# A change to a kernel

A Trainium2 kernel in Tile. Each change is traced through the code before it is run; then its result is given, and at the end why.

## The inputs

From the reference program:

~~~python
D_MODEL = 1024
BATCH = 1
SEQ = 512
DEPTH = 2
CHUNK = 64
N_A_LAYERS = DEPTH // 2
N_B_LAYERS = DEPTH - N_A_LAYERS
HEAD_DIM = 64
N_MIX_HEADS = (3 * D_MODEL // 4) // HEAD_DIM
D_MIX = N_MIX_HEADS * HEAD_DIM
N_MEM_HEADS = 4
D_MEMQ = D_MODEL - D_MIX
N_MEM = 256
LORA_W = 64
LORA_A = 64
LORA_V = 32
LORA_G = 128
LN_X_EPS = 64e-5
RMS_EPS = 1e-6
LEFT_CHUNKS = 8
BAND = (LEFT_CHUNKS + 1) * CHUNK
PAD_LEN = LEFT_CHUNKS * CHUNK
REL_CLIP = 256
REL_TABLE = CHUNK + REL_CLIP
D_FF = 256 * ((8 * D_MODEL // 3 + 255) // 256)
CONV_W = 3
kernel_name = 'hybrid_rwkv7_chunkattn_yoco_mem'
~~~

## The kernel

This version passes the check below. Parts that the changes do not touch are left out, as marked.

~~~python
import math
from contextlib import ExitStack
import numpy as np
import concourse.bass as bass
import concourse.tile as tile
from concourse import mybir
from concourse._compat import with_exitstack
F32 = mybir.dt.float32
F32R = mybir.dt.float32r
AF = mybir.ActivationFunctionType
ALU = mybir.AluOpType
AX = mybir.AxisListType
I32 = mybir.dt.int32
PSUM = bass.MemoryType.PSUM
P = 128
S = 512
KD = 8
NPAIR = 6
NFF = 22
NMEM = 256
NCH = 8
RMS_EPS = 1e-6
LN_X_EPS = 64e-5
_VEC = [
# ... lines 25 to 29 left out
    ("cw0_0", 22), ("cw1_0", 22), ("cw2_0", 22), ("cb_0", 22),
    ("cw0_1", 22), ("cw1_1", 22), ("cw2_1", 22), ("cb_1", 22),
]
VOFF = {}
_o = 0
for _n, _c in _VEC:
    VOFF[_n] = (_o, _c)
    _o += _c
NVEC = _o
_CST = [("ident", 128), ("ones_d", 2), ("blk1", 128), ("blkc", 128), ("hs1", 2), ("hsm", 2),
        ("m1", 128), ("i64", 64), ("x0", 256)]
NCST0 = 130
COFF = {}
_o = 0
for _n, _c in _CST:
    COFF[_n] = (_o, _c)
    _o += _c
NCST = _o
def _constants():
    f = np.float32
    c = np.zeros((P, NCST), f)
    def put(name, a):
        o, n = COFF[name]
        c[:, o:o + n] = a
    i = np.arange(P)
    same = (i[:, None] // 64) == (i[None, :] // 64)
    put("ident", np.eye(P, dtype=f))
    put("ones_d", np.full((P, 2), 1.0 / 1024, f))
    put("blk1", same.astype(f))
    hs = ((i[:, None] // 64) == np.arange(2)[None, :]).astype(f)
    put("hs1", hs)
    put("hsm", hs / f(64))
    put("blkc", np.eye(P, dtype=f) - same.astype(f) / f(64))
    s = (i % 64)[:, None]
    t = np.arange(64)[None, :]
    put("m1", np.concatenate([(s < t), (s <= t)], axis=1).astype(f))
    put("i64", (s == t).astype(f))
    put("x0", (np.arange(32)[None, None, :] == 4 * np.arange(8)[None, :, None] + (i // 32)[:, None, None])
        .astype(f).reshape(P, 256))
    return c
def weave(gens, tc=None):
    live = [[g[0], float(g[1]), 0.0, 0.0, g[2] if len(g) > 2 else 0, None] for g in gens]
    now = 0.0
    while live:
        free = [e for e in live if e[5] is None or e[5]()]
        ready = [e for e in free if e[3] <= now]
        if not ready:
            now = min(e[3] for e in free)
            continue
        e = min(ready, key=lambda x: (x[1] <= 0, x[2] / (x[1] or 1.0)))
        e[5] = None
        try:
            with tc.high_priority(e[4]) if e[4] else ExitStack():
                y = next(e[0])
        except StopIteration:
            live.remove(e)
            continue
        if callable(y):
            e[5] = y
            continue
        cost, wait = y if isinstance(y, tuple) else (y, 0)
        now += cost
        e[2] += cost
        e[3] = now + wait
@with_exitstack
def trunk_kernel(ctx, tc, A, out):
    nc = tc.nc
    PE, V, SC, GP = nc.tensor, nc.vector, nc.scalar, nc.gpsimd
    cp = ctx.enter_context(tc.tile_pool(name="cp", bufs=1))
    wp = ctx.enter_context(tc.tile_pool(name="wp", bufs=3))
    dp = ctx.enter_context(tc.tile_pool(name="dp", bufs=1, space=bass.MemoryType.DRAM))
    banks = {}
    def open_banks(stack, **n):
        for k, b in n.items():
            banks[k] = stack.enter_context(tc.tile_pool(name="ps" + k, bufs=b, space=PSUM))
    open_banks(ctx, D=2)
    cst = cp.tile([P, NCST0], F32, name="cst")
    cs2 = []
    vec = cp.tile([P, NVEC], F32, name="vec")
    r1h = cp.tile([P, KD, S], F32R, name="r1h")
    r1l = cp.tile([P, KD, S], F32R, name="r1l")
    acc = cp.tile([P, S], F32, name="acc")
    rho = cp.tile([P, S], F32, name="rho")
    rc = cp.tile([P, 4], F32, name="rc")
    def C(name, lo=0, n=None):
        o, w = COFF[name]
        t, o = (cst, o) if o < NCST0 else (cs2[0], o - NCST0)
        return t[:, o + lo:o + lo + (w if n is None else n)]
    def Vc(name, i):
        return vec[:, VOFF[name][0] + i:VOFF[name][0] + i + 1]
    def ps_d(shape=(P, S)):
        return banks["D"].tile(list(shape), F32, name="psd", tag="psd")
    def ps_s(shape=(P, S)):
        return banks["S"].tile(list(shape), F32, name="pss", tag="pss")
    def ps_l(shape=(P, S)):
        return banks["L"].tile(list(shape), F32, name="psl", tag="psl")
    def ps_f(shape=(P, S)):
        return banks["F"].tile(list(shape), F32, name="psf", tag="psf")
    def ups():
        return ps_s((P, 8, 64))
    def open_tmp(stack, n):
        banks["tmp"] = stack.enter_context(tc.tile_pool(name="ep", bufs=n))
    def tmp(dt=F32, shape=(P, S)):
        return banks["tmp"].tile(list(shape), dt, name="tmp", tag="tmp")
    lo_on = [0]
    def split_w(raw, n, src=None):
        hi = wp.tile([P, 1024], F32R, name="whi", tag="whi")
        lo = wp.tile([P, 1024], F32R, name="wlo", tag="wlo")
        SC.copy(hi[:, :n], raw)
        if src is not None:
            SC.activation(lo[:, :n], raw, AF.Copy, scale=-1.0)
            GP.dma_start(lo[:, :n], src, accum_op=ALU.add)
        else:
            V.tensor_tensor(lo[:, :n], raw, hi[:, :n], op=ALU.subtract)
        return hi, lo
    def load_w(src, n=1024):
        raw = wp.tile([P, 1024], F32, name="wraw", tag="wraw", bufs=2)
        nc.sync.dma_start(raw[:, :n], src)
        return split_w(raw[:, :n], n, src if lo_on[0] else None)
    def mm3(ps, wh, wl, ah, al, start, stop):
        PE.matmul(ps, wh, ah, start=start, stop=False)
        PE.matmul(ps, wh, al, start=False, stop=False)
        PE.matmul(ps, wl, ah, start=False, stop=stop)
    K8 = list(range(8))
    def dense(ps, units, act, order=None, start=True, stop=True):
        ks = [(w, j, k) for w, kk in units for j, k in enumerate(kk)]
        if order is not None:
            ks = [next(q for q in ks if q[2] == k) for k in order]
        for n, ((wh, wl), j, k) in enumerate(ks):
            ah, al = act(k)
# ... lines 160 to 167 left out
    def run(g):
        for y in g:
            assert not callable(y) or y()
    def pair_of(h_, l_):
        return lambda k: (h_[:, k], l_[:, k])
    def split_to(h_, l_, src):
        SC.copy(h_, src)
        V.tensor_tensor(l_, src, h_, op=ALU.subtract)
    def rsqrt_small(pool, a, n):
        r = pool.tile([P, 8], F32, name="rsq", tag="rsq")
        q = pool.tile([P, 8], F32, name="rsq2", tag="rsq2")
        V.tensor_scalar(r[:, :n].bitcast(I32), a.bitcast(I32), -0.5, 1597463007.0, op0=ALU.mult, op1=ALU.add)
        for _ in range(3):
            V.tensor_tensor(q[:, :n], r[:, :n], r[:, :n], op=ALU.mult)
            V.scalar_tensor_tensor(q[:, :n], q[:, :n], -0.5, a, op0=ALU.mult, op1=ALU.mult)
            V.scalar_tensor_tensor(r[:, :n], q[:, :n], 1.5, r[:, :n], op0=ALU.add, op1=ALU.mult)
        return r
    def norm_tile(src, m, gain, h_, l_):
        sq = acc if m == 0 else tmp()
        SC.activation(sq[:], src, AF.Square)
        if m:
            V.tensor_tensor(acc[:], acc[:], sq[:], op=ALU.add)
        if gain is not None:
            scaled_split(src, m, gain, h_, l_)
    def scaled_split(src, m, gain, h_, l_):
        SC.activation(h_[:, m], src, AF.Copy, scale=Vc(gain, m))
        V.scalar_tensor_tensor(l_[:, m], src, Vc(gain, m), h_[:, m], op0=ALU.mult, op1=ALU.subtract)
    def norm_rho(acc_, rho_, n=4, rc_=None):
        run(norm_steps(acc_, rho_, n, rc_))
    def norm_steps(acc_, rho_, n=4, rc_=None):
        ps = ps_s()
        for t in range(n):
            PE.matmul(ps[:, 2 * t:2 * t + 2], acc_[:, t * P:(t + 1) * P], C("ones_d"), start=True, stop=True)
        a = cp.tile([P, 8], F32, name="rha", tag="rha")
        V.tensor_scalar(a[:, :n], ps[:, 0:2 * n:2], RMS_EPS, None, op0=ALU.add)
        r = rsqrt_small(cp, a[:, :n], n)
        if rc_ is not None:
            V.tensor_copy(rc_[:, :n], r[:, :n])
        yield 0
        bc = tmp()
        V.tensor_copy(bc[:, :n * P].rearrange("p (t c) -> p t c", c=P), r[:, :n].unsqueeze(2).to_broadcast([P, n, P]))
        pt = ps_s()
        for t in range(n):
            PE.transpose(pt[:, t * P:(t + 1) * P], bc[:, t * P:(t + 1) * P], C("ident"))
        SC.copy(rho_, pt[:, :n * P])
    def mem_attention(l, score, cost, dst, pr_tile, pt_tile):
        prs, pts = {}, {}
        def rows(f, hh):
            st = cp.tile([P, 16], F32, name="mst", tag="mst", bufs=2)
            for q2 in range(2):
                pp_ = prs[f, hh, q2] = pr_tile(hh, q2)
                ps = ps_s()
                for qq in range(2):
                    score(ps[:, qq * 256:(qq + 1) * 256], f, hh, slice((q2 * 2 + qq) * P, (q2 * 2 + qq + 1) * P))
                yield cost
                V.tensor_reduce(st[:, q2 * 2:q2 * 2 + 2], ps[:].rearrange("p (a b) -> p a b", a=2),
                                axis=AX.X, op=ALU.max, negate=True)
                for qq in range(2):
                    qt = q2 * 2 + qq
# ... lines 227 to 233 left out
        def turn(f, hh):
            for kt in range(2):
                ps = ps_s()
                for qt in range(4):
                    o = (qt % 2) * 256 + kt * P
                    PE.transpose(ps[:, qt * P:(qt + 1) * P], prs[f, hh, qt // 2][:, o:o + P], C("ident"))
                yield 430
                t_ = pts[f, hh, kt] = pt_tile(f, hh, kt)
                SC.copy(t_, ps[:])
        def values(f):
            pso = ps_s()
            for kt in range(2):
                for hh in range(2):
                    hs = slice(hh * 64, hh * 64 + 64)
                    PE.matmul(pso[hs, :], vm[l][:, kt, (f * 2 + hh) * 64:(f * 2 + hh + 1) * 64], pts[f, hh, kt],
                              start=kt == 0, stop=kt == 1)
            yield 1720
            dst(f, pso)
# ... lines 252 to 261 left out
    def mem_cost(score):
        return 2 * (2 * (2 * score + 2 * 430) + 1720)
    def out_ahead(l, act, order, n, pre):
        for m in range(n):
            w = load_w(A["w_out"][l, m])
            ps = ps_d()
            pre.append((w, ps))
            yield from dense(ps[:], [(w, K8)], act, order=order, stop=False)
# ... lines 270 to 283 left out
    SEVEN = [j for j in range(4, 18) if j % 3 != 0]
    HT = (slice(0, 256), slice(256, 512))
    def ffn(l, hp, ih, il, h_, l_, xT, after, last=None):
        f3h = hp.tile([P, NFF - 8, S], F32R, name="f3h")
        f3l = hp.tile([P, NFF - 8, S], F32R, name="f3l")
        xd = dp.tile([KD, P, S], F32, name="xd", tag="xd", bufs=2)
        act = pair_of(ih, il)
        def hid(j):
            return (h_[:, j], l_[:, j]) if j < 8 else (f3h[:, j - 8], f3l[:, j - 8])
        def low(k):
            return (f3h, f3l)[k // 2][:, 10 + 2 * (k % 2):12 + 2 * (k % 2)]
        def high(k):
            return xh[0][:, 2 * k:2 * k + 2]
        xh = []
        def B(r, c):
            return lambda k: (ih[:, 4 * r + k, HT[c]], il[:, 4 * r + k, HT[c]])
        def T(n):
            n -= 1
            return lambda k: (high(k)[:, n // 2, HT[n % 2]], low(k)[:, n // 2, HT[n % 2]])
        def sums(k):
            u, w = tmp(), tmp()
            for t_, q in ((u, k), (w, k + 4)):
                nc.sync.dma_start(t_[:], xd[q])
                SC.activation(t_[:], t_[:], AF.Copy, scale=Vc(f"ln2_{l}", q))
            t12, t34 = tmp(), tmp()
            V.tensor_tensor(t12[:, HT[0]], u[:, HT[1]], u[:, HT[0]], op=ALU.subtract)
            V.tensor_tensor(t34[:, HT[0]], w[:, HT[1]], u[:, HT[1]], op=ALU.subtract)
            V.tensor_tensor(t12[:, HT[1]], w[:, HT[1]], t12[:, HT[0]], op=ALU.subtract)
            V.tensor_tensor(t34[:, HT[1]], w[:, HT[0]], t12[:, HT[1]], op=ALU.subtract)
            for n, t_ in enumerate((t12, t34)):
                split_to(high(k)[:, n], low(k)[:, n], t_[:])
        def gated(j, g, v):
            c = tmp()
            SC.activation(c[:], g[:], AF.Identity, scale=Vc(f"cw2_{l}", j), bias=Vc(f"cb_{l}", j))
            V.scalar_tensor_tensor(c[:, 1:S], g[:, 0:S - 1], Vc(f"cw1_{l}", j), c[:, 1:S], op0=ALU.mult, op1=ALU.add)
            V.scalar_tensor_tensor(c[:, 2:S], g[:, 0:S - 2], Vc(f"cw0_{l}", j), c[:, 2:S], op0=ALU.mult, op1=ALU.add)
            SC.activation(c[:], c[:], AF.Gelu)
            V.tensor_tensor(c[:], v, c[:], op=ALU.mult)
            split_to(*hid(j), c[:])
        def eight(j):
# ... lines 324 to 335 left out
            gated(j, g, pv[:])
        def prod(ps, w, o, a, start=True):
            wh, wl = w
            for k in range(4):
                ws = slice(o + k * P, o + k * P + P)
                ah, al = a(k)
                PE.matmul(ps, wh[:, ws], ah, start=start and k == 0, stop=False, skip_group_check=not start)
                PE.matmul(ps, wh[:, ws], al, start=False, stop=False, skip_group_check=not start)
            for k in range(4):
                PE.matmul(ps, wl[:, o + k * P:o + k * P + P], a(k)[0], start=False, stop=k == 3,
                          skip_group_check=not start)
        def own(name, n):
            return tuple(hp.tile([P, n], F32R, name=name + q, tag=name + q) for q in "hl")
        def split2(w, raw):
            split_to(w[0][:], w[1][:], raw)
            return w
        def seven(j):
            rv = wp.tile([P, 1024], F32, name="wraw", tag="wraw", bufs=2)
            rg = hp.tile([P, 1024], F32, name="rg", tag="rg", bufs=2)
# ... lines 355 to 389 left out
        xh.append(mid.tile([P, KD, S], F32R, name="xh", tag="xT"))
        rest = None
        for j in range(NFF):
# ... lines 393 to 405 left out
            if j == SEVEN[-1] + 1:
                xT = mid.tile([P, KD, S], F32, name="xT", tag="xT")
# ... lines 408 to 424 left out
    HS = (top, bot)
    mid = ctx.enter_context(tc.tile_pool(name="mid", bufs=1))
    xT = mid.tile([P, KD, S], F32, name="xT", tag="xT")
# ... lines 428 to 431 left out
    open_banks(actx, S=4, L=2)
    open_tmp(actx, 6)
    lp = actx.enter_context(tc.tile_pool(name="lp", bufs=1))
    cs2.append(lp.tile([P, NCST - NCST0], F32, name="cs2"))
    kmT0 = lp.tile([P, 2, NMEM], F32, name="kmT0")
    vm0 = lp.tile([P, 2, 256], F32, name="vm0")
    vm = {0: vm0}
    kv1 = dp.tile([2, P, 2, 256], F32, name="kv1", tag="kv1")
    gsh = lp.tile([P, S], F32R, name="gsh")
    gsl = lp.tile([P, S], F32R, name="gsl")
    zw = lp.tile([P, S], F32R, name="zw")
    E = lp.tile([P, NCH, 65], F32, name="E")
    Tts = [lp.tile([P, NCH, 64], F32, name=f"Tt{n_}") for n_ in range(3)]
    om = lp.tile([P, 18], F32, name="om")
    blk1 = lp.tile([P, P], F32R, name="blk1")
    zs = lp.tile([P, S], F32R, name="zs")
    kneg = lp.tile([P, 6], F32, name="kneg")
    oka, kah = (lp.tile([P, 6], F32, name=n_) for n_ in ("oka", "kah"))
    aw0h = lp.tile([P, 12], F32, name="aw0h")
    kp = actx.enter_context(tc.tile_pool(name="kp", bufs=1))
    def kt_(name, shape=(P, S), bufs=None, dt=F32):
        if bufs is None:
            return kp.tile(list(shape), dt, name=name, tag=name)
        return kp.tile(list(shape), dt, name=name, tag=name, bufs=bufs)
    def flat(t, n):
        return t[:].rearrange("p a b c -> p (a b c)").rearrange("p (m s) -> p m s", m=n)
    def bc8(ap):
        return ap.unsqueeze(1).to_broadcast([P, 8, 64])
    def lora_load(idx):
        raw = wp.tile([P, 1024], F32, name="wraw", tag="wraw", bufs=2)
        nc.sync.dma_start(raw[:], A["lora"][idx])
        return raw
    nc.sync.dma_start(vec, A["vec"])
    xs = [kt_("Lr", (P, 32, 32))[:].rearrange("p a b -> p (a b)").rearrange("p (m s) -> p m s", m=2),
          kt_("MQ", (P, 8, 128))[:].rearrange("p a b -> p (a b)").rearrange("p (m s) -> p m s", m=2)]
    xs += [flat(kt_("AR", (P, NCH, 2, 64), bufs=2), 2) for _ in range(2)]
    lraw = []
    for q in range(4):
# ... lines 470 to 474 left out
    lraw.append(lora_load(1))
    memT = [flat(kt_("VT", (P, 3, NCH, 64), bufs=2), 6)[:, 0:4] for _ in range(2)]
    for u in range(2):
        nc.sync.dma_start(memT[u], A["memT"][:, 4 * u:4 * u + 4])
# ... lines 479 to 484 left out
    hact = pair_of(r1h, r1l)
    mh, ml = (flat(kt_("ML", (P, 2, NCH, 192), bufs=2), 12)[:, 0:8].bitcast(F32R) for _ in range(2))
    macc = kt_("W", (P, 8, 64))[:].rearrange("p c t -> p (c t)")
    mrc = lp.tile([P, 4], F32, name="mrc")
    def lora_split(idx, raw):
        w = split_w(raw[:], 1024)
        mraw = xT[:, 3 * idx:3 * idx + 2].rearrange("p m s -> p (m s)")
        r3 = raw[:].rearrange("p (k f) -> p k f", k=8)
        m3 = mraw.rearrange("p (k f) -> p k f", k=8)
        for nm, lo, hi_ in ([("mux_w", 0, 64), ("mux_a", 64, 128)] if idx == 0 else [("mux_g", 0, 128)]):
            o, n = VOFF[nm]
            V.tensor_tensor(m3[:, :, lo:hi_], r3[:, :, lo:hi_],
                            vec[:, o:o + 8].unsqueeze(2).to_broadcast([P, 8, hi_ - lo]), op=ALU.mult)
        return w, split_w(mraw, 1024)
    for m in range(KD):
        scaled_split(xs[m // 2][:, m % 2], m, "ln1_0", r1h, r1l)
        if m == 1:
            lw = lora_split(0, lraw[0])
    for m in range(KD):
        sq = acc if m == 0 else tmp()
        SC.activation(sq[:], xs[m // 2][:, m % 2], AF.Square)
        if m:
            V.tensor_tensor(acc[:], acc[:], sq[:], op=ALU.add)
    norm_rho(acc, rho[:])
    GP.memset(acc[:], 1.0)
    GP.memset(acc[:, 0:S:64], 0.0)
    V.tensor_copy(blk1[:], C("blk1"))
    o_ = VOFF["mu_r"][0]
    V.tensor_scalar(om[:], vec[:, o_:o_ + 18], -1.0, 1.0, op0=ALU.mult, op1=ALU.add)
    o_ = VOFF["k_k"][0]
    V.tensor_scalar(kneg[:], vec[:, o_:o_ + 6], -1.0, None, op0=ALU.mult)
    o_ = VOFF["k_a"][0]
    V.tensor_scalar(oka[:], vec[:, o_:o_ + 6], -0.5, 1.0, op0=ALU.mult, op1=ALU.add)
    V.tensor_scalar(kah[:], vec[:, o_:o_ + 6], 0.5, None, op0=ALU.mult)
    o_ = VOFF["a0"][0]
    V.tensor_scalar(aw0h[:], vec[:, o_:o_ + 12], 0.5, None, op0=ALU.mult)
    def lora_pair(idx, w, wm):
# ... lines 522 to 527 left out
        V.tensor_tensor(z[:], pa[:], rho[:], op=ALU.mult)
        V.tensor_tensor(z[:], z[:], b_[:], op=ALU.subtract)
        V.tensor_tensor(z[:, 1:S], z[:, 1:S], b_[:, 0:S - 1], op=ALU.add)
        if idx == 0:
            SC.activation(z[0:64, :], z[0:64, :], AF.Tanh)
            SC.copy(zw[0:64, :], z[0:64, :])
            SC.copy(zs[64:128, :], z[64:128, :])
            V.tensor_tensor(zw[64:128, :], z[0:64, :], zw[0:64, :], op=ALU.subtract)
            V.tensor_tensor(zs[0:64, :], z[64:128, :], zs[64:128, :], op=ALU.subtract)
        else:
            SC.activation(z[:], z[:], AF.Tanh, scale=0.5)
            V.tensor_scalar(z[:], z[:], 0.5, 0.5, op0=ALU.mult, op1=ALU.add)
            split_to(gsh[:], gsl[:], z[:])
    def mem_kv():
        norm = norm_steps(macc[:, :NMEM], macc[:, NMEM:], 2, mrc)
        yield next(norm)
        for l in range(2):
            km, vm_ = (kmT0, vm0) if l == 0 else (tmp(F32, (P, 2, 256)) for _ in range(2))
            for f in range(2):
                w = load_w(A["w_memk"][l, f])
# ... lines 548 to 552 left out
            for u in range(2):
                wh, wl = load_w(A["w_memv"][l, u])
                for j in range(4):
                    k = u * 4 + j
                    for t in range(2):
                        ws = slice(j * 256, (j + 1) * 256)
                        ts = slice(t * P, (t + 1) * P)
                        pt = ps[t][:, :256]
                        PE.matmul(pt, mh[:, k, ts], wh[:, ws], start=k == 0, stop=False)
                        PE.matmul(pt, ml[:, k, ts], wh[:, ws], start=False, stop=False)
                        PE.matmul(pt, mh[:, k, ts], wl[:, ws], start=False, stop=k == 7)
                    yield 650
            for t in range(2):
                SC.activation(vm_[:, t], ps[t][:, :256], AF.Copy, scale=mrc[:, t:t + 1])
            if l:
                nc.sync.dma_start(kv1[0], km)
                nc.sync.dma_start(kv1[1], vm_)
    MEMKV_COST = 2 * (16 * 648 + 8 * 650) + 600
    def c3(ap):
        return ap.rearrange("p (c t) -> p c t", c=NCH)
    I64 = COFF["i64"][0] - NCST0
    def head_rsqrt(sq, sel, fix, bank):
        ps = bank()
        for t in range(4):
            PE.matmul(ps[:, 2 * t:2 * t + 2], sq[:, t * P:(t + 1) * P], C(sel), start=True, stop=True)
        a = kt_("hra", (P, 8), bufs=2)
        fix(a[:], ps[:, 0:8])
        r = rsqrt_small(kp, a[:], 8)
        yield 700, 3000
        bc = tmp()
        V.tensor_copy(bc[:].rearrange("p (g c) -> p g c", c=64), r[:].unsqueeze(2).to_broadcast([P, 8, 64]))
        pt = bank()
        for t in range(4):
            PE.transpose(pt[:, t * P:(t + 1) * P], bc[:, t * P:(t + 1) * P], C("ident"))
        yield pt
    U = [(c, h, HS[h], HS[1 - h]) for c in range(NCH) for h in range(2)]
    MC = 16 * 80
    def prepare(i, T):
        if i > 1:
            lo_on[0] = 1
        T["w"] = load_w(A["wA"][i * 3 + 1])
        wa = kt_("wa", (P, 2, P))
        for h in range(2):
            nc.sync.dma_start(wa[HS[h]], A["wa2"][i].rearrange("p (a f) -> p a f", a=2))
        wah = kt_("wah", (P, 2, P), dt=F32R)
        wal = kt_("wal", (P, 2, P), dt=F32R)
        split_to(wah[:], wal[:], wa[:])
        pz = ps_s()
        pa = ps_s()
        PE.matmul(pz[:], wah[:, 0], zw[:], start=True, stop=False)
        PE.matmul(pa[:], wah[:, 1], zs[:], start=True, stop=False)
        PE.matmul(pz[:], wal[:, 0], zw[:], start=False, stop=True)
        PE.matmul(pa[:], wal[:, 1], zs[:], start=False, stop=True)
        yield 860
        sig = tmp()
# ... lines 608 to 611 left out
        def proj(j, nm, nxt):
            w = T.pop("w")
            if nm == "r":
                lo_on[0] = int(i > 0)
            if nxt is not None:
                T["w"] = load_w(A["wA"][i * 3 + nxt])
            ps = ps_d()
            yield from dense(ps[:], [(w, K8)], hact)
            p_ = tmp()
            V.tensor_tensor(p_[:], ps[:], rho[:], op=ALU.mult)
            d = vs[i % 2] if nm == "v" else kt_("krv", bufs=2)[:]
            SC.activation(d, p_[:], AF.Copy, scale=om[:, j * 6 + i:j * 6 + i + 1])
            V.scalar_tensor_tensor(d[:, 1:S], p_[:, 0:S - 1], Vc("mu_" + nm, i), d[:, 1:S], op0=ALU.mult, op1=ALU.add)
            T[nm] = d
        dE = kt_("dE", (P, NCH), bufs=3)
        Ei = kt_("Ei")
        KB = KBs[i % 2]
        AR = kt_("AR", (P, NCH, 2, 64), bufs=2)
        Tt = Tts[i % 3]
        bon = kt_("bon", bufs=3)
        kn = kt_("kn")
        kh = kt_("kh")
        def decay():
            cum = tmp()
            V.tensor_tensor_scan(cum[:], acc[:], sig[:], 0.0, op0=ALU.mult, op1=ALU.add)
            SC.activation(E[:, :, 1:65], c3(cum[:]), AF.Exp, scale=-math.exp(-0.5))
            SC.copy(dE[:], E[:, :, 64])
            SC.activation(Ei[:], cum[:], AF.Exp, scale=math.exp(-0.5))
            yield 0
        def keys():
            k = T["k"]
            SC.activation(kn[:], k, AF.Copy, scale=kneg[:, i:i + 1])
            sq = tmp()
            SC.activation(sq[:], kn[:], AF.Square)
            hr = head_rsqrt(sq, "hs1", lambda o, p: V.tensor_scalar(o, p, 1e-24, None, op0=ALU.max), ps_s)
            yield next(hr)
            pr_ = next(hr)
            V.tensor_tensor(kn[:], kn[:], pr_[:], op=ALU.mult)
            V.tensor_tensor(AR[:, :, 0, :], c3(kn[:]), E[:, :, 0:64], op=ALU.mult)
            b = tmp()
            V.scalar_tensor_tensor(b[:], th[:], 1.0, kn[:], op0=ALU.add, op1=ALU.mult)
            V.scalar_tensor_tensor(KB[:, :, 1, :], c3(b[:]), -0.5, c3(Ei[:]), op0=ALU.mult, op1=ALU.mult)
            f = tmp()
            SC.activation(f[:], th[:], AF.Identity, scale=kah[:, i:i + 1], bias=oka[:, i:i + 1])
            V.tensor_tensor(kh[:], k, f[:], op=ALU.mult)
            V.tensor_tensor(KB[:, :, 0, :], c3(kh[:]), c3(Ei[:]), op=ALU.mult)
            yield 430
            psl = ups()
            for c, h, ap, vp in U:
                PE.matmul(psl[ap, c], AR[ap, c, 0], KB[ap, c, 1], start=True, stop=True)
            Lc = kt_("Lc", (P, NCH, 32))
            d1 = dp.tile([4, NCH, 32, 32], F32, name="d1", tag="d1", bufs=2)
            for u in range(4):
                rw = slice(u * 32, u * 32 + 32)
                SC.copy(Lc[rw], psl[rw, :, u % 2 * 32:u % 2 * 32 + 32])
                nc.sync.dma_start(d1[u].rearrange("c i s -> i c s"), Lc[rw])
            SC.copy(KB[:, :, 2, :], KB[:, :, 0, :])
            Lr = kt_("Lr", (P, 32, 32))
            for g in range(4):
                nc.sync.dma_start(Lr[g * 32:g * 32 + 32], d1[:].rearrange("u c i s -> (u c) i s"))
            X = kt_("Xs", (P, 8, 32))
            V.tensor_copy(X[:].rearrange("p m i -> p (m i)"), C("x0"))
            for q in range(31):
                k, n = q // 4 + 1, 31 - q
                L1 = Lr[:, q + 1:, q:q + 1]
                if k <= 2:
                    for m in range(k):
                        V.scalar_tensor_tensor(X[:, m, q + 1:], L1[:, :, 0], X[:, m, q:q + 1], X[:, m, q + 1:],
                                               op0=ALU.mult, op1=ALU.add)
                    continue
                u = kt_("Xu", (P, 80))
                uv = u[:, 0:k * n].rearrange("p (m i) -> p m i", i=n)
                V.tensor_tensor(uv, L1.rearrange("p i o -> p o i").to_broadcast([P, k, n]),
                                X[:, 0:k, q:q + 1].to_broadcast([P, k, n]), op=ALU.mult)
                V.tensor_tensor(X[:, 0:k, q + 1:], X[:, 0:k, q + 1:], uv, op=ALU.add)
            d2 = dp.tile([4, NCH, 8, 4, 32], F32, name="d2", tag="d2", bufs=2)
            for g in range(4):
                nc.sync.dma_start(d2[:, :, :, g, :].rearrange("u c m i -> (u c) m i"), X[g * 32:g * 32 + 32])
            for u in range(4):
                rw = slice(u * 32, u * 32 + 32)
                nc.sync.dma_start(Tt[rw, :, u % 2 * 32:u % 2 * 32 + 32], d2[u].rearrange("c m g i -> (m g) c i"))
            yield MC
        def bonus():
# ... lines 695 to 698 left out
            rkh, rkl = tmp(F32R), tmp(F32R)
            split_to(rkh[:], rkl[:], rk[:])
            yield 0
            pb = ps_s()
            PE.matmul(pb[:], blk1[:], rkh[:], start=True, stop=False)
            PE.matmul(pb[:], blk1[:], rkl[:], start=False, stop=True)
            T["pb"] = pb
            yield 430
        kk, bo = keys(), bonus()
        at = {1: decay(), 7: kk, 8: kk, 10: kk, 12: bo}
        for n, y in enumerate(chain(proj(1, "k", 0), proj(0, "r", 2), proj(2, "v", None))):
            yield y
            if n + 1 in at:
                y = next(at[n + 1])
                if y:
                    yield y
        yield 0, 1500
        yield next(bo)
        V.tensor_tensor(bon[:], T["pb"][:], T["v"], op=ALU.mult)
        T.update(KB=KB, AR=AR, dE=dE, bon=bon, Tt=Tt)
    PREP_COST = 24 * 648 + 860 + 700 + 430 + MC + 430
    def front(i, T):
        v, KB, AR, Tt = c3(T["v"]), T["KB"], T["AR"], T["Tt"]
        ML = kt_("ML", (P, 2, NCH, 192), bufs=2)
        for c4 in range(2):
            ps = [ps_s((P, 4, 128)) for _ in range(2)]
            for c in range(4):
                cc = c4 * 4 + c
                for h in range(2):
                    PE.matmul(ps[h][:, c], KB[HS[h], cc, 1 - h:3 - h].rearrange("p s t -> p (s t)"),
                              AR[HS[h], cc].rearrange("p s t -> p (s t)"), start=True, stop=True)
            for h in range(2):
                V.tensor_tensor(ML[:, h, c4 * 4:c4 * 4 + 4, 0:128], ps[h][:],
                                C("m1").unsqueeze(1).to_broadcast([P, 4, 128]), op=ALU.mult)
            yield 1000
        Rq = kt_("Rq", (P, 8, 64), bufs=2)
        SC.copy(Rq[:], AR[:, :, 1, :])
        VT = kt_("VT", (P, 3, NCH, 64), bufs=2)
        def rows_kb():
            ps = [ups(), ups()]
            for c in range(8):
                for h in range(2):
                    PE.transpose(ps[h][:, c], KB[HS[h], c, 1 - h:3 - h].rearrange("p s t -> p (s t)"),
                                 cs2[0][HS[h], I64:I64 + 64])
            for h in range(2):
                SC.copy(ML[:, h, :, 128:192], ps[h][:])
        def rows_av():
            ps = [ups(), ups()]
            for c in range(8):
                for h in range(2):
                    PE.matmul(ps[h][HS[h], c], AR[HS[h], c, 0], cs2[0][HS[h], I64:I64 + 64], start=True, stop=True)
                for h in range(2):
                    PE.matmul(ps[h][HS[1 - h], c], v[HS[h], c], C("blkc", h * 64, 64)[HS[h]], start=True, stop=True)
            for h in range(2):
                SC.copy(VT[:, h], ps[h][:])
# ... lines 754 to 758 left out
    FRONT_COST = 2 * 1000 + 1000 + 800
    def own_tiles():
        return (kt_("W", (P, 8, 64)), kt_("MQ", (P, 8, 128)), kt_("X", (P, 8, 32)), kt_("Tl", (P, NCH, 32)),
                kt_("g2h", (P, P), dt=F32R), kt_("g2l", (P, P), dt=F32R), ps_l)
    def other_tiles():
        ar = kt_("AR", (P, NCH, 2, 64), bufs=2)[:].rearrange("p c s t -> p (c s t)")
        part = lambda o, n: ar[:, o:o + 8 * n].rearrange("p (c t) -> p c t", c=8)
        mq = kt_("Lr", (P, 32, 32))[:].rearrange("p a b -> p (a b)").rearrange("p (c t) -> p c t", c=8)
        g = kt_("Xs", (P, 2, P), dt=F32R)
        return part(0, 64), mq, part(512, 32), part(768, 32), g[:, 0], g[:, 1], ps_d
    def back(i, T, dst, tiles=own_tiles, go=None):
        Rq, dE, bon, ML, VT, Tt = (T[n] for n in ("Rq", "dE", "bon", "ML", "VT", "Tt"))
        W, MQ, X5, Tl, g2h, g2l, bank = tiles()
        g2 = tmp(F32, (P, P)) if go is not None else kt_("g2", (P, P))
        nc.sync.dma_start(g2, A["g2"][i])
        split_to(g2h[:], g2l[:], g2[:])
        for lo in (slice(0, 32), slice(64, 96)):
            V.transpose(Tl[lo], Tt[lo, :, 0:32])
        ps = ups()
        for c, h, ap, vp in U:
            lo, hi_ = slice(h * 64, h * 64 + 32), slice(h * 64 + 32, h * 64 + 64)
            PE.matmul(ps[hi_, c, 0:32], ML[lo, h, c, 32:64], Tl[lo, c], start=True, stop=True,
                      tile_position=(h * 64, h * 64 + 32))
        for h in range(2):
            hi_ = slice(h * 64 + 32, h * 64 + 64)
            SC.copy(X5[hi_], ps[hi_, :, 0:32])
        yield 650
        ps = ups()
        for c, h, ap, vp in U:
            PE.matmul(ps[ap, c], ML[vp, h, c, 0:64], VT[vp, h, c], start=True, stop=True)
        SC.copy(VT[:, 2], ps[:])
        yield MC
        ps = ups()
        for c, h, ap, vp in U:
            lo, hi_ = slice(h * 64, h * 64 + 32), slice(h * 64 + 32, h * 64 + 64)
            PE.matmul(ps[lo, c, 0:32], X5[hi_, c], Tt[hi_, c, 32:64], start=True, stop=True,
                      tile_position=(h * 64 + 32, h * 64))
        for h in range(2):
            lo = slice(h * 64, h * 64 + 32)
            SC.copy(Tt[lo, :, 32:64], ps[lo, :, 0:32])
        yield 650, 400
        for c4 in (slice(0, 4), slice(4, 8)):
            ps = ps_s((P, 4, 2, 64))
            for c in range(c4.start, c4.stop):
                for h in range(2):
                    PE.matmul(ps[HS[h], c % 4], Tt[HS[h], c], VT[HS[h], h:3:2 - h, c], start=True, stop=True)
            SC.copy(W[:, c4], ps[:, :, 0])
            for h in range(2):
                SC.copy(VT[HS[h], h, c4], ps[HS[h], :, 1])
            yield 1100
        G, St = VT[:, 2], W
        yield 0, 300
        for c4 in (slice(0, 4), slice(4, 8)):
            ps = ps_s((P, 4, 128))
            for c in range(c4.start, c4.stop):
                for h in range(2):
                    PE.matmul(ps[HS[h], c % 4], W[HS[h], c], ML[HS[h], h, c, 64:192], start=True, stop=True)
            V.tensor_tensor(MQ[:, c4, 64:128], ps[:, :, 64:128], C("i64").unsqueeze(1).to_broadcast([P, 4, 64]), op=ALU.add)
            V.tensor_tensor(MQ[:, c4, 0:64], ps[:, :, 0:64], Rq[:, c4], op=ALU.add)
            yield 1100
        psg = ups()
        for c, h, ap, vp in U:
            PE.matmul(psg[ap, c], ML[:, h, c, 128:192], VT[:, h, c], start=True, stop=True)
        V.tensor_tensor(G, psg[:], dE[:].unsqueeze(2).to_broadcast([P, NCH, 64]), op=ALU.mult)
        SC.copy(St[:, 1], G[:, 0])
        yield MC
        psc = bank((P, 8, 64))
        psy = bank((P, 8, 64))
        for c in range(8):
            for h in range(2):
                PE.matmul(psy[HS[h], c], VT[:, h, c], ML[:, h, c, 64:128], start=c == 0, stop=False)
        yield 1700
        for c in range(8):
            if 0 < c < 7:
                for h in range(2):
                    PE.matmul(psc[HS[h], c], MQ[HS[h], c, 64:128], St[HS[h], c], start=True, stop=True)
                V.scalar_tensor_tensor(St[:, c + 1], psc[:, c], dE[:, c:c + 1], G[:, c], op0=ALU.mult, op1=ALU.add)
                yield 150
            if c:
                for h in range(2):
                    PE.matmul(psy[HS[h], c], St[HS[h], c], MQ[HS[h], c, 0:64], start=False, stop=c == 7)
                yield 150, (600 if c < 7 else 0)
        yc = tmp()
        SC.copy(yc[:], psy[:].rearrange("p c t -> p (c t)"))
        T["state"] = True
        sq = tmp()
        SC.activation(sq[:], yc[:], AF.Square)
        yield 0, 1700
        hr = head_rsqrt(sq, "hsm", lambda o, p: V.tensor_scalar(o, p, LN_X_EPS, None, op0=ALU.add), ps_s)
        yield next(hr)
        pr_ = next(hr)
        if go is not None:
            yield go
        pg = ps_s() if i == NPAIR - 1 else ps_l()
        mm3(pg[:], g2h[:], g2l[:], gsh[:], gsl[:], True, True)
        V.tensor_tensor(yc[:], yc[:], pr_[:], op=ALU.mult)
        V.scalar_tensor_tensor(yc[:], yc[:], Vc("lnx_w", i), bon[:], op0=ALU.mult, op1=ALU.add)
        dst(i, yc, pg)
        yield 1080
    BACK_COST = 2 * 650 + 2 * MC + 4 * 1100 + 1700 + 6 * 150 + 7 * 150 + 700 + 1080
    mixd = dp.tile([4, P, S], F32, name="mixd", tag="mixd")
    def dst_mix(i, yc, pg):
        V.scalar_tensor_tensor(yc[:], yc[:], Vc("lnx_b", i), pg[:], op0=ALU.add, op1=ALU.mult)
        if i < 4:
            nc.sync.dma_start(mixd[i], yc[:])
        else:
            split_to(r1h[:, i], r1l[:, i], yc[:])
    def q_mem(src, act, qm):
        for f in range(2):
            w = load_w(src(f))
            ps = ps_d()
            yield from dense(ps[:], [(w, K8)], act)
            V.scalar_tensor_tensor(qm[f], ps[:], 0.125, rho[:], op0=ALU.mult, op1=ALU.mult)
    def dst_mem(f, pso):
        SC.copy(r1h[:, 6 + f], pso[:])
        V.tensor_tensor(r1l[:, 6 + f], pso[:], r1h[:, 6 + f], op=ALU.subtract)
    def flush_mix():
        for m in range(4):
            t_ = tmp()
            nc.sync.dma_start(t_[:], mixd[m])
            split_to(r1h[:, m], r1l[:, m], t_[:])
            yield 1
    def chain(*gs_):
        for g in gs_:
            yield from g
    def lora_one():
        yield from lora_pair(1, *lora_split(1, lraw[1]))
# ... lines 886 to 888 left out
    for _ in range(3):
        next(first)
    for m in range(KD):
        sq = macc[:, :NMEM] if m == 0 else tmp()[:, :NMEM]
        SC.activation(sq, memT[m // 4][:, m % 4], AF.Square)
        if m:
            V.tensor_tensor(macc[:, :NMEM], macc[:, :NMEM], sq, op=ALU.add)
    for m in range(KD):
        src = memT[m // 4][:, m % 4]
        SC.activation(mh[:, m], src, AF.Copy, scale=Vc("mem_norm", m))
        V.scalar_tensor_tensor(ml[:, m], src, Vc("mem_norm", m), mh[:, m], op0=ALU.mult, op1=ALU.subtract)
    weave([(first, .981 * PREP_COST), (chain(lora_one(), mem_kv()), 16 * 648 + MEMKV_COST)])
    act1 = hact
# ... lines 902 to 910 left out
    def score_a(ps, f, hh, qc):
        PE.matmul(ps, qmA[f][HS[hh], qc], kmT0[HS[hh], f], start=True, stop=True)
# ... lines 913 to 915 left out
    def told(g, n):
        yield from g
        over.add(n)
    AHEAD = [0, 1, 2, 3, 6, 7, 4]
    NA = 4
# ... lines 921 to 938 left out
    def later(ns):
        yield 0, ns
# ... lines 941 to 952 left out
    mid2 = ctx.enter_context(tc.tile_pool(name="mid2", bufs=1))
    r2h = mid2.tile([P, KD, S], F32R, name="r2h")
    r2l = mid2.tile([P, KD, S], F32R, name="r2l")
    act2 = pair_of(r2h, r2l)
    fctx = ExitStack()
    open_banks(fctx, S=2, F=4)
# ... lines 959 to 961 left out
    with fctx:
        hp = fctx.enter_context(tc.tile_pool(name="hpA", bufs=1))
        xT = ffn(0, hp, r2h, r2l, r1h, r1l, xT, lambda xT, m: norm_tile(xT[:, m], m, "ln1_1", r2h, r2l))
        norm_rho(acc, rho[:], 4, rc)
    with ExitStack() as bctx:
        open_banks(bctx, S=6)
        open_tmp(bctx, 4)
        bp = bctx.enter_context(tc.tile_pool(name="bp", bufs=1))
        ap_ = bctx.enter_context(tc.tile_pool(name="ap", bufs=2))
        mixb = dp.tile([KD, P, S], F32, name="mixb", tag="mixb")
        kmT1, vm1 = (bp.tile([P, 2, 256], F32, name=n_) for n_ in ("kmT1", "vm1"))
# ... lines 973 to 975 left out
        def put_aside(m, src):
            t_ = tmp()
            SC.copy(t_[:], src)
            nc.sync.dma_start(mixb[m], t_[:])
        def take_back(*ms):
            for m in ms:
                yield lambda: (m if m < 4 else f"m{m - 6}") in done
                t_ = tmp()
                nc.sync.dma_start(t_[:], mixb[m])
                split_to(r2h[:, m], r2l[:, m], t_[:])
                yield 1
# ... lines 987 to 989 left out
        LAG = 3
        UNITS = [0, 1, "m0", "m1", 2, 3, 4, 5]
        def after_unit(i, n):
            at = UNITS.index(i) - n
            return lambda: at < 0 or UNITS[at] in done
        def q_proj(i, T, unit=None):
            yield after_unit(i if unit is None else unit, 3)
            w = load_w(A["wB"][i])
            ps = ps_d()
            yield from dense(ps[:], [(w, K8)], act2)
            q = tmp()
            V.scalar_tensor_tensor(q[:], ps[:], 0.125, rho[:], op0=ALU.mult, op1=ALU.mult)
            qs = ap_.tile([P, 2, S], F32R, name="qs", tag="qs", bufs=3)
            for h in range(2):
                SC.copy(qs[HS[h], h], q[HS[h]])
                V.tensor_tensor(qs[HS[1 - h], h], q[HS[h]], qs[HS[h], h], op=ALU.subtract)
            T["q"] = qs
        def k_proj(i, T):
# ... lines 1008 to 1013 left out
            ks = ap_.tile([P, 2, S], F32R, name="ks", tag="ks")
            kl = ap_.tile([P, 2, S], F32R, name="kl", tag="kl")
# ... lines 1016 to 1022 left out
        def v_proj(g):
            yield lambda: g < 2 or 2 * g - 3 in done
            vS[g] = ap_.tile([P, 4, 256], F32, name="vS", tag="vS")
# ... lines 1026 to 1039 left out
        def attention(i, T):
            yield lambda: "k" in T and i // 2 in vS
            qs, (ks, kl) = T["q"], T["k"]
            big = [ap_.tile([P, S], F32, name="big", tag="big", bufs=3) for hh in range(2)]
# ... lines 1044 to 1046 left out
            pts = [ap_.tile([P, 4, S], F32, name="ptT", tag="ptT", bufs=3) for hh in range(2)]
            sbs = {}
            def rows(hh, qt):
                n = (qt + 1) * P
                st = ap_.tile([P, 4], F32, name="st", tag="st", bufs=6)
# ... lines 1052 to 1056 left out
                sb = sbs[hh, qt] = ap_.tile([P, S], F32, name="sb", tag="sb", bufs=4)
# ... lines 1058 to 1062 left out
            def turn(hh, qt):
                n = (qt + 1) * P
                pst_ = ps_s()
                for kt in range(qt + 1):
                    PE.transpose(pst_[:, kt * P:(kt + 1) * P], sbs[hh, qt][:, kt * P:(kt + 1) * P], C("ident"))
                yield n * 0.85
                SC.copy(pts[hh][:, 0:qt + 1, qt * P:(qt + 1) * P], pst_[:, :n].rearrange("p (a b) -> p a b", b=P))
# ... lines 1070 to 1088 left out
        ATT_COST = 2 * 1280 * 1.7 + 2300
# ... lines 1090 to 1093 left out
        def pt_tile(f, hh, kt):
            if f not in ptB:
                ptB[f] = ap_.tile([P, 4, S], F32, name="ptT", tag="ptT", bufs=3)
            return ptB[f][:, hh * 2 + kt]
        Tm = [{}, {}]
        def mem_qk(f):
            yield from q_proj(6 + f, Tm[f], f"m{f}")
            yield after_unit(f"m{f}", 2)
            ks = ap_.tile([P, 2, S], F32R, name="ks", tag="ks")
            kl = ap_.tile([P, 2, S], F32R, name="kl", tag="kl")
            for h in range(2):
                SC.copy(ks[HS[h], h, :NMEM], kmT1[HS[h], f])
                SC.copy(ks[HS[1 - h], h, :NMEM], kmT1[HS[h], f])
                for rows_ in HS:
                    V.tensor_tensor(kl[rows_, h, :NMEM], kmT1[HS[h], f], ks[HS[h], h, :NMEM], op=ALU.subtract)
            Tm[f]["k"] = ks, kl
        def score_b(ps, f, hh, qc):
            ks, kl = Tm[f]["k"]
            PE.matmul(ps, Tm[f]["q"][:, hh, qc], ks[:, hh, :NMEM], start=True, stop=False)
            PE.matmul(ps, Tm[f]["q"][:, hh, qc], kl[:, hh, :NMEM], start=False, stop=True)
        def dst_memb(f, pso):
            put_aside(6 + f, pso[:])
            done.add(f"m{f}")
        def wait_for(c):
            yield c
        memB = mem_attention(1, score_b, 430, dst_memb,
                             lambda hh, q2: ap_.tile([P, S], F32, name="sb", tag="sb", bufs=4), pt_tile)
        pre = []
        att = [attention(i, Tb[i]) for i in range(NPAIR)]
        weave([(chain(*att[:2], wait_for(lambda: "k" in Tm[1]), memB, *att[2:]), NPAIR * ATT_COST + mem_cost(430)),
               (chain(*qk(1), mem_qk(0), mem_qk(1), v_proj(1), *qk(2), *qk(3), v_proj(2), q_proj(4, Tb[4]),
                      q_proj(5, Tb[5]), k_proj(4, Tb[4]), take_back(0, 1, 2, 6, 7), k_proj(5, Tb[5]), take_back(3),
                      out_ahead(1, act2, [0, 1, 2, 6, 7, 3], 2, pre)),
                1.05 * (6 * 16 * 648 + 2 * 32 * 324 + 12 * 648))])
    with ExitStack() as fctx:
        open_banks(fctx, S=2, F=4)
        open_tmp(fctx, 6)
        hp = fctx.enter_context(tc.tile_pool(name="hpB", bufs=1))
        out_proj(1, act2, "ln2_1", r1h, r1l, xT, [0, 1, 2, 6, 7, 3, 4, 5], pre, [0, 1, 2, 6, 7, 3])
        norm_rho(acc, rho[:])
        def after(xT, m):
            norm_tile(xT[:, m], m, None, None, None)
            SC.activation(xT[:, m], xT[:, m], AF.Copy, scale=Vc("ln_f", m))
        def finish(us, hid, xT):
            m = KD - 1
            hts = (slice(0, 256), slice(256, 512))
            def half(u):
                ps = pss[u] = ps_d((P, 256))
                yield from dense(ps[:], us, lambda k: tuple(t[:, hts[u]] for t in hid(k)))
            def store(u):
# ... lines 1144 to 1155 left out
                for g in range(0, KD, 4):
                    o = wp.tile([P, 1024], F32, name="wraw", tag="wraw", bufs=2)
# ... lines 1158 to 1166 left out
def _wtile(w, nf=P):
    nk = w.shape[0] // P
    nm = w.shape[1] // nf
    return np.ascontiguousarray(w.reshape(nk, P, nm, nf).transpose(2, 1, 0, 3).reshape(nm, P, nk * nf))
def _vtile(w):
    n = w.shape[1] // 256
    return np.ascontiguousarray(w.reshape(2, 4, P, n, 256).transpose(3, 0, 2, 1, 4).reshape(n, 2, P, 1024))
def _cols(v):
    return v.reshape(-1, P).T
def layout(i):
    g = {k: np.asarray(v) for k, v in i.items()}
    A = {}
# ... lines 1179 to 1193 left out
    wa = _wtile(g["a_w_in"][0])
# ... lines 1195 to 1216 left out
def kernel(**inputs):
# ... lines 1218 to 1221 left out
    A = layout(inputs)
    nc = _bacc.Bacc("TRN2", target_bir_lowering=False, num_devices=1)
    arrays, aps = {}, {}
    for name, a in A.items():
        arrays[f"in_{name}_dram"] = a
        aps[name] = nc.dram_tensor(f"in_{name}_dram", a.shape, _mybir.dt.from_np(a.dtype), kind="ExternalInput").ap()
    out = nc.dram_tensor("out_0_dram", (P, KD, S), F32, kind="ExternalOutput").ap()
# ... lines 1229 to 1234 left out
~~~

## The check

Each version is built for the chip and then run in the instruction-level simulator with its race detector on. The run must end, and the outputs must be finite and agree with the reference within bounds. A version can fail by a data race, a semaphore race, a deadlock, NaN or inf, wrong values, a read of memory that it has not written, or a refusal by the build. The simulator fills memory that was never written with NaN and refuses most reads of bytes that still belong to an earlier tile. Tile gives a tile its slot at its first write; tiles of one tag take their slots in the order in which the code first writes them, while other ready work may be reordered; a deadlock over slots is found when the kernel is built.

## Change 1, to the kernel above

~~~diff
--- before.py
+++ after.py
@@ -36,7 +36,7 @@
     VOFF[_n] = (_o, _c)
     _o += _c
 NVEC = _o
-_CST = [("ident", 128), ("ones_d", 2), ("blk1", 128), ("blkc", 128), ("hs1", 2), ("hsm", 2),
+_CST = [("ident", 128), ("ones_d", 2), ("blkc", 128), ("hsel", 48), ("hput", 512),
         ("m1", 128), ("i64", 64), ("x0", 256)]
 NCST0 = 130
 COFF = {}
@@ -55,10 +55,10 @@
     same = (i[:, None] // 64) == (i[None, :] // 64)
     put("ident", np.eye(P, dtype=f))
     put("ones_d", np.full((P, 2), 1.0 / 1024, f))
-    put("blk1", same.astype(f))
-    hs = ((i[:, None] // 64) == np.arange(2)[None, :]).astype(f)
-    put("hs1", hs)
-    put("hsm", hs / f(64))
+    j = np.arange(48)[None, :]
+    put("hsel", ((j >= 16) & (j < 32) & (j // 8 % 2 == i[:, None] // 64)).astype(f))
+    j = np.arange(512)[None, :]
+    put("hput", (i[:, None] % 64 == 8 * (j // 64)).astype(f))
     put("blkc", np.eye(P, dtype=f) - same.astype(f) / f(64))
     s = (i % 64)[:, None]
     t = np.arange(64)[None, :]
@@ -174,8 +174,8 @@
         SC.copy(h_, src)
         V.tensor_tensor(l_, src, h_, op=ALU.subtract)
     def rsqrt_small(pool, a, n):
-        r = pool.tile([P, 8], F32, name="rsq", tag="rsq")
-        q = pool.tile([P, 8], F32, name="rsq2", tag="rsq2")
+        r = pool.tile([P, max(n, 4)], F32, name="rsq", tag="rsq")
+        q = pool.tile([P, max(n, 4)], F32, name="rsq2", tag="rsq2")
         V.tensor_scalar(r[:, :n].bitcast(I32), a.bitcast(I32), -0.5, 1597463007.0, op0=ALU.mult, op1=ALU.add)
         for _ in range(3):
             V.tensor_tensor(q[:, :n], r[:, :n], r[:, :n], op=ALU.mult)
@@ -198,7 +198,7 @@
         ps = ps_s()
         for t in range(n):
             PE.matmul(ps[:, 2 * t:2 * t + 2], acc_[:, t * P:(t + 1) * P], C("ones_d"), start=True, stop=True)
-        a = cp.tile([P, 8], F32, name="rha", tag="rha")
+        a = cp.tile([P, 4], F32, name="rha", tag="rha")
         V.tensor_scalar(a[:, :n], ps[:, 0:2 * n:2], RMS_EPS, None, op0=ALU.add)
         r = rsqrt_small(cp, a[:, :n], n)
         if rc_ is not None:
@@ -508,7 +508,9 @@
     norm_rho(acc, rho[:])
     GP.memset(acc[:], 1.0)
     GP.memset(acc[:, 0:S:64], 0.0)
-    V.tensor_copy(blk1[:], C("blk1"))
+    blkd = tmp(F32, (P, P))
+    V.tensor_tensor(blkd[:], C("ident"), C("blkc"), op=ALU.subtract)
+    V.tensor_scalar(blk1[:], blkd[:], 64.0, None, op0=ALU.mult)
     o_ = VOFF["mu_r"][0]
     V.tensor_scalar(om[:], vec[:, o_:o_ + 18], -1.0, 1.0, op0=ALU.mult, op1=ALU.add)
     o_ = VOFF["k_k"][0]
@@ -571,20 +573,25 @@
     def c3(ap):
         return ap.rearrange("p (c t) -> p c t", c=NCH)
     I64 = COFF["i64"][0] - NCST0
-    def head_rsqrt(sq, sel, fix, bank):
-        ps = bank()
-        for t in range(4):
-            PE.matmul(ps[:, 2 * t:2 * t + 2], sq[:, t * P:(t + 1) * P], C(sel), start=True, stop=True)
-        a = kt_("hra", (P, 8), bufs=2)
-        fix(a[:], ps[:, 0:8])
-        r = rsqrt_small(kp, a[:], 8)
-        yield 700, 3000
-        bc = tmp()
-        V.tensor_copy(bc[:].rearrange("p (g c) -> p g c", c=64), r[:].unsqueeze(2).to_broadcast([P, 8, 64]))
-        pt = bank()
-        for t in range(4):
-            PE.transpose(pt[:, t * P:(t + 1) * P], bc[:, t * P:(t + 1) * P], C("ident"))
+    def head_rsqrt(sq, fix):
+        ps = ps_s((P, 64))
+        for u in range(2):
+            for g in range(4):
+                t = g * P + u * 64
+                PE.matmul(ps[32 * g:32 * g + 32], C("hsel", 16 - 16 * u, 32), sq[:, t:t + 64], start=u == 0,
+                          stop=u == 1, tile_position=(0, 32 * g))
+        a = kt_("hra", (P, 64))
+        fix(a[:], ps[:])
+        r = rsqrt_small(kp, a[:], 64)
+        yield 400, 3000
+        pt = [ps_s((P, 256)) for _ in range(2)]
+        for u in range(4):
+            for g in range(2):
+                PE.matmul(pt[g][:, u * 64:u * 64 + 64], C("hput", P * u, P)[HS[g]], r[HS[g], :64], start=True, stop=True)
         yield pt
+    def times_heads(x, pt):
+        for g in range(2):
+            V.tensor_tensor(x[:, HT[g]], x[:, HT[g]], pt[g][:], op=ALU.mult)
     U = [(c, h, HS[h], HS[1 - h]) for c in range(NCH) for h in range(2)]
     MC = 16 * 80
     def prepare(i, T):
@@ -643,10 +650,9 @@
             SC.activation(kn[:], k, AF.Copy, scale=kneg[:, i:i + 1])
             sq = tmp()
             SC.activation(sq[:], kn[:], AF.Square)
-            hr = head_rsqrt(sq, "hs1", lambda o, p: V.tensor_scalar(o, p, 1e-24, None, op0=ALU.max), ps_s)
+            hr = head_rsqrt(sq, lambda o, p: V.tensor_scalar(o, p, 1e-24, None, op0=ALU.max))
             yield next(hr)
-            pr_ = next(hr)
-            V.tensor_tensor(kn[:], kn[:], pr_[:], op=ALU.mult)
+            times_heads(kn[:], next(hr))
             V.tensor_tensor(AR[:, :, 0, :], c3(kn[:]), E[:, :, 0:64], op=ALU.mult)
             b = tmp()
             V.scalar_tensor_tensor(b[:], th[:], 1.0, kn[:], op0=ALU.add, op1=ALU.mult)
@@ -659,7 +665,7 @@
             psl = ups()
             for c, h, ap, vp in U:
                 PE.matmul(psl[ap, c], AR[ap, c, 0], KB[ap, c, 1], start=True, stop=True)
-            Lc = kt_("Lc", (P, NCH, 32))
+            Lc = kt_("Xs", (P, 8, 32))
             d1 = dp.tile([4, NCH, 32, 32], F32, name="d1", tag="d1", bufs=2)
             for u in range(4):
                 rw = slice(u * 32, u * 32 + 32)
@@ -679,7 +685,7 @@
                         V.scalar_tensor_tensor(X[:, m, q + 1:], L1[:, :, 0], X[:, m, q:q + 1], X[:, m, q + 1:],
                                                op0=ALU.mult, op1=ALU.add)
                     continue
-                u = kt_("Xu", (P, 80))
+                u = kt_("Xu", (P, 76))
                 uv = u[:, 0:k * n].rearrange("p (m i) -> p m i", i=n)
                 V.tensor_tensor(uv, L1.rearrange("p i o -> p o i").to_broadcast([P, k, n]),
                                 X[:, 0:k, q:q + 1].to_broadcast([P, k, n]), op=ALU.mult)
@@ -769,9 +775,9 @@
     def back(i, T, dst, tiles=own_tiles, go=None):
         Rq, dE, bon, ML, VT, Tt = (T[n] for n in ("Rq", "dE", "bon", "ML", "VT", "Tt"))
         W, MQ, X5, Tl, g2h, g2l, bank = tiles()
-        g2 = tmp(F32, (P, P)) if go is not None else kt_("g2", (P, P))
+        g2 = tmp(F32, (P, P))[:] if go is not None else kt_("wa", (P, 2, P))[:, 0]
         nc.sync.dma_start(g2, A["g2"][i])
-        split_to(g2h[:], g2l[:], g2[:])
+        split_to(g2h[:], g2l[:], g2)
         for lo in (slice(0, 32), slice(64, 96)):
             V.transpose(Tl[lo], Tt[lo, :, 0:32])
         ps = ups()
@@ -844,14 +850,14 @@
         sq = tmp()
         SC.activation(sq[:], yc[:], AF.Square)
         yield 0, 1700
-        hr = head_rsqrt(sq, "hsm", lambda o, p: V.tensor_scalar(o, p, LN_X_EPS, None, op0=ALU.add), ps_s)
+        hr = head_rsqrt(sq, lambda o, p: V.tensor_scalar(o, p, 1.0 / 64, LN_X_EPS, op0=ALU.mult, op1=ALU.add))
         yield next(hr)
         pr_ = next(hr)
         if go is not None:
             yield go
         pg = ps_s() if i == NPAIR - 1 else ps_l()
         mm3(pg[:], g2h[:], g2l[:], gsh[:], gsl[:], True, True)
-        V.tensor_tensor(yc[:], yc[:], pr_[:], op=ALU.mult)
+        times_heads(yc[:], pr_)
         V.scalar_tensor_tensor(yc[:], yc[:], Vc("lnx_w", i), bon[:], op0=ALU.mult, op1=ALU.add)
         dst(i, yc, pg)
         yield 1080
~~~

### Trace

**Step 1. The diff, hunk by hunk.**
- `_CST`: drops `blk1`, `hs1`, `hsm`; adds `hsel` (48) and `hput` (512), both in `cs2`.
- `_constants`: fills them.
- `rsqrt_small`: `rsq`, `rsq2` become `max(n, 4)` wide.
- `norm_steps`: `rha` is 4 wide.
- `blk1`: formed from `ident - blkc` through a `tmp`.
- `head_rsqrt`: 8 accumulating matmuls into one S bank, `hra` 64 wide with one slot, 8 matmuls into two S tiles; new `times_heads`.
- `keys`: new call; `Lc` moves to tag `Xs`; `Xu` is 76 wide.
- `back`: `g2` moves to tag `wa`; 1/64 moves into `fix`; `pr_` is two S tiles.

**Step 2. Constants.** Offsets: `blkc` 130, `hsel` 258, `hput` 306, `m1` 818, `i64` 946, `x0` 1010, `NCST` 1266. `C` and `I64` derive from `COFF`. The load of `cs2` is left out. `ident - blkc` equals `same/64`, and times 64 gives `same`, exactly. The operands `cst` and `cs2[0]` both start at partition 0. `n` in `norm_steps` is 4 or 2, so width 4 suffices.

**Step 3. First matmul stage, values.** `hsel[p, j]` is 1 for j in 16..23 when p < 64, and for j in 24..31 when p ≥ 64.
- u=0: `C("hsel", 16, 32)`, columns 16..47. Output rows 0..7 hold head 0, rows 8..15 head 1, rows 16..31 zero. Tokens `g*128..+64`, chunk 2g.
- u=1: `C("hsel", 0, 32)`, columns 0..31. Rows 0..15 get zero added, 16..23 head 0, 24..31 head 1. Tokens `g*128+64..`, chunk 2g+1.

Row `32g + 16u + 8h + 0..7` therefore holds the sum for head h, chunk 2g+u. All 128×64 elements are written, so `fix(a[:], ps[:])` reads nothing unwritten. The last read, g=3, u=1, is `sq[:, 448:512]`, in range.

**Step 4. Do four open groups in one bank clear each other's bits?** The Trainium skill, "PSUM — Partial Sum Buffer", gives the zero region as the bank times the quadrants the matmul writes, and calls groups in different quadrants independent. Each `start=True` writes 32 partitions at `32*g`, one quadrant. The u=1 matmuls find their bits set and add. `tile_position=(0, 32*g)` agrees with operand partition 0 and output partition 32g. All eight are row tile 0 with K=128, differing only in column tile.

**Step 5. Second stage.** `hput[p, j]` is 1 where `p % 64 == 8*(j//64)`. For slice `P*u`, output partition o selects local row `16u + 8*(o//64)`. In half g this is global row `64g + 16u + 8h`.
- g=0, u=0: rows 0 and 8, chunk 0.
- g=0, u=2: rows 32 and 40, first-stage quadrant 1, first half, chunk 2.
- g=1, u=3: rows 112 and 120, quadrant 3, second half, chunk 7.

`pt[g]` column block u is chunk 4g+u, token `256g + 64u`, which matches `HT[g]`. The unselected rows of `r` are finite because `fix` applies `max 1e-24` or adds the epsilon. The two row tiles (partitions 0 and 64) write `pt[0]` and `pt[1]`, two live tiles in separate banks, which removes the row-tile collision the PSUM page warns of. Every matmul has `start=True, stop=True`; it clears bits only, and earlier columns keep their data. `times_heads` has one PSUM input per instruction. The scale `1.0 / 64` replaces `hsm`.

**Step 6. `Xu` width.** `k*n`: q=8 gives 3·23=69, q=12 gives 4·19=76, q=16 gives 5·15=75, q=20 gives 66, q=28 gives 24. The maximum is 76, which fits exactly.

**Step 7. Can `Lc` and `X` share the single `Xs` slot?** `Lc` is written by `SC.copy(Lc[rw], ...)` and read only by the four stores to `d1`. `X` is first written by `V.tensor_copy(X[:]..., C("x0"))` and now waits for those stores, which need nothing from `X`. The next `Lc` waits for the previous `X` to be stored to `d2`, which depends only on the earlier vector chain. The third user is `g = kt_("Xs", (P, 2, P))` in `other_tiles`, held until `mm3` at the end of `back`. It is first written at the start of that `back`; had a `keys` followed it, `X` would already wait on it. The new point is that ScalarE's `Lc` copy would wait too. The calling lines are left out; `other_tiles` also takes `Lr` and `AR`, which points to use after the last `prepare`.

**Step 8. `g2` in tag `wa`.** The `wa` tile of `prepare` is read only by `split_to(wah[:], wal[:], wa[:])`, issued before the first `yield`. `g2` is written by DMA over `[:, 0]` and read over the same `[:, 0]`. Its readers write `g2h`, `g2l`, which wait for the previous `back`'s `mm3`. A later `prepare`'s `wa` load then waits for that split. The previous `mm3` is written earlier in the code than this `g2` when backs with `own_tiles` run in turn, so the wait points backwards and forms no cycle.

**Step 9. `hra` with one slot.** `a` is written by `fix` and read by `rsqrt_small`, all before `yield 400, 3000`. `r` (tag `rsq`, one slot in `kp`) lives across the yield until the second-stage matmuls. Suppose `keys` and `back` interleave there: the second caller's `r` waits for the first caller's matmuls, written later in the code. Those matmuls need two S slots rather than one. Meanwhile the second caller's `ps` is released by its `fix`, which needs only `hra`, freed by the first `rsqrt_small`. That link holds no bank.

**Step 10. S banks, four slots: can the extra tile close a cycle?** In `keys`, `times_heads` follows `next(hr)` at once, so both tiles free quickly. In `back` with `go is None`, `pt` (2) plus `pg` (S only for i=5) is 3 at most, with no yield before the readers. With `go`, both `pt` tiles stay live across `yield go`; their release comes after another generator's progress. Two slots remain for that stream, where three remained before. The other `back` needs `ps` (1), released by `fix`, then `pt` (2): total 4. If that other one is i=5, `pg = ps_s()` is a fifth request. Its `pt` readers are `times_heads(yc[:], pr_)`, written after `mm3` but independent of `pg`, so they can run and free two slots, and `pg` then gets one. A third concurrent stream holding an S tile that waits on these could close a cycle; the weave lines are left out. The yield cost 700→400 also shifts the interleaving.

**Step 11. SBUF space.** Per partition: `cs2` grows from 708 to 1136 columns, +1712 B. `hra` 64→256, +192; `rsq`, `rsq2` in `kp` +448. Freed: `Lc` 1024, `g2` 512, `Xu` 16 before padding (304 pads to 320, so 0), `cp` 3×16 before padding. Net growth is about 800 B. The total cannot be formed from the printed lines, and the trimming suggests a tight budget.

**Step 12. Weighing.** Indices, values and PSUM bits trace correctly, and no fault is certain. Possible faults, in order met: a space refusal at build from about 800 B of growth, then a slot deadlock from two S tiles held across `yield go`. The riskiest new access is the four interleaved accumulation groups in one bank, closed by `ps[32 * g:32 * g + 32]`, which keeps each in its own quadrant. The forecast is a pass.

Verdict before the run: it passes the check (chance of passing: 62 in 100).

### Result

The version passed the check.

## Why change 1 passed

A near version failed with a data race:

~~~text
PsumBankConflict: PSUM bank conflict (core 0): PE WRITE(pss_559) and the earlier PE WRITE(pss_559) both use PSUM bank 3, partitions 0-31, and nothing orders them: the earlier instruction is PE instruction #225 and engine PE is only synchronized with PE instructions through #202. PSUM collision: two Tensor Engine matmuls from different row tiles (stationary operands at SBUF partitions 0 and 64, tiling mode 32x128) write the same PSUM bank quadrant (partitions 0-127 and 0-127) without ordering. The PE array runs different row tiles of one tiling mode concurrently; on trn2 this is NRT error 1004 (PSUM_COLLISION) at 4 or more fp32 columns per matmul and silently wrong sums at 1-2 columns.
[cut]
~~~

From that version to this one (the hunks that bear on the fault; 5 others are left out):

~~~diff
--- before.py
+++ after.py
@@ -37,5 +37,5 @@
     _o += _c
 NVEC = _o
-_CST = [("ident", 128), ("ones_d", 2), ("blk1", 128), ("blkc", 128), ("hsel", 48), ("hput", 256),
+_CST = [("ident", 128), ("ones_d", 2), ("blkc", 128), ("hsel", 48), ("hput", 512),
         ("m1", 128), ("i64", 64), ("x0", 256)]
 NCST0 = 130
@@ -56,9 +56,8 @@
     put("ident", np.eye(P, dtype=f))
     put("ones_d", np.full((P, 2), 1.0 / 1024, f))
-    put("blk1", same.astype(f))
     j = np.arange(48)[None, :]
-    put("hsel", ((j >= 16) & (j < 32) & ((j // 8) % 2 == i[:, None] // 64)).astype(f))
-    j = np.arange(256)[None, :]
-    put("hput", (i[:, None] % 32 == 16 * (j // 128) + 8 * (j % 128 // 64)).astype(f))
+    put("hsel", ((j >= 16) & (j < 32) & (j // 8 % 2 == i[:, None] // 64)).astype(f))
+    j = np.arange(512)[None, :]
+    put("hput", (i[:, None] % 64 == 8 * (j // 64)).astype(f))
     put("blkc", np.eye(P, dtype=f) - same.astype(f) / f(64))
     s = (i % 64)[:, None]
@@ -577,23 +578,19 @@
         for u in range(2):
             for g in range(4):
-                gs = slice(32 * g, 32 * g + 32)
                 t = g * P + u * 64
-                PE.matmul(ps[gs], C("hsel", 16 - 16 * u, 32), sq[:, t:t + 64], start=u == 0, stop=u == 1,
-                          tile_position=(0, 32 * g))
-        a = kt_("hra", (P, 64), bufs=2)
+                PE.matmul(ps[32 * g:32 * g + 32], C("hsel", 16 - 16 * u, 32), sq[:, t:t + 64], start=u == 0,
+                          stop=u == 1, tile_position=(0, 32 * g))
+        a = kt_("hra", (P, 64))
         fix(a[:], ps[:])
         r = rsqrt_small(kp, a[:], 64)
         yield 400, 3000
-        pt = [ps_s((P, 2, P)) for _ in range(2)]
-        for u in range(2):
-            for g in range(4):
-                gs = slice(32 * g, 32 * g + 32)
-                PE.matmul(pt[g % 2][:, g // 2, u * 64:u * 64 + 64], C("hput", 128 * u, 128)[gs], r[gs, :64],
-                          start=True, stop=True, tile_position=(32 * g, 0))
+        pt = [ps_s((P, 256)) for _ in range(2)]
+        for u in range(4):
+            for g in range(2):
+                PE.matmul(pt[g][:, u * 64:u * 64 + 64], C("hput", P * u, P)[HS[g]], r[HS[g], :64], start=True, stop=True)
         yield pt
     def times_heads(x, pt):
-        x4 = x.rearrange("p (a b c) -> p a b c", a=2, b=2)
-        for b in range(2):
-            V.tensor_tensor(x4[:, :, b], x4[:, :, b], pt[b][:], op=ALU.mult)
+        for g in range(2):
+            V.tensor_tensor(x[:, HT[g]], x[:, HT[g]], pt[g][:], op=ALU.mult)
     U = [(c, h, HS[h], HS[1 - h]) for c in range(NCH) for h in range(2)]
     MC = 16 * 80
~~~

The change could most easily have broken in the second matmul stage of `head_rsqrt`. The rule comes from the Trainium skill, "PSUM — Partial Sum Buffer", and the message agrees with it: TensorE writes from different row tiles may not share a bank at the same time, although column tiles may.

The near version used four 32-row tiles, `tile_position=(32 * g, 0)`, but only two PSUM tiles, `pt[g % 2]`. Row tiles at partitions 0 and 64 (g=0 and g=2) both wrote `pt[0]` over all 128 partitions. The message names stationary operands at partitions 0 and 64, mode 32x128, outputs on partitions 0-127, both in `pss_559`, so these matmuls are the pair: no other printed matmul has that mode. g=1 and g=3 share `pt[1]` in the same way; no message shows that pair.

This version contracts over 64 rows, `C("hput", P * u, P)[HS[g]]` against `r[HS[g], :64]`, and writes `pt[g][:, u * 64:u * 64 + 64]`. There are two row tiles and two live tiles from `ps_s((P, 256))`, so each bank has one row tile. `hput` widens to 512 columns so that block u selects local row 16u + 8h of the 64.

The first stage shares one bank, but all its matmuls are one row tile in separate column tiles. The pass is a simulator result; the chip was not run.

The trace in hindsight. The forecast was right. Step 5 decided the near version's fault: each row tile writes its own bank. Step 12 ranked the first stage as riskiest, while the failure shown lies in the second.

Step 11 holds in "`cs2` grows from 708 to 1136 columns, +1712 B": the old total was 838, so `cs2` had 708; the new is 1266, so 1136; both hold. Its net, 1712 + 192 + 448 − 1536, is 816 B, which it gives as about 800 B; `hra` had two 32 B slots, so "+192" holds for 64→256. 

Steps 2, 7, 10 and 11 rested on left-out lines. The pass settles the space and slot-deadlock doubts for this build.

To carry over. When a change adds matmuls whose operands start at different SBUF partitions, list for each row tile the PSUM tile it writes, and check that no two unordered row tiles of one tiling mode share a bank quadrant; an index such as `g % 2` over four row tiles breaks this.
